# A change to a kernel

A Trainium2 kernel in Tile for eight cores. Each change is traced through the code before it is run; then its result is given, and at the end why.

## The inputs

From the reference program:

~~~python
D_MODEL = 1024
BATCH = 1
SEQ = 1024
DEPTH = 1
MIX_WIDTH = D_MODEL
POOL_CH = D_MODEL // 4
POOL_GROUPS = 4
POOL_GROUP_DIM = POOL_CH // POOL_GROUPS
POOL_WINDOWS = (2, 4, 8, 16)
CONV_CH = D_MODEL // 4
DW_CONV_LEN = 31
MEM_TOKENS = 256
MEM_HEADS = 4
MEM_CH = D_MODEL // 2
MEM_HEAD_DIM = MEM_CH // MEM_HEADS
IN_PROJ_WIDTH = POOL_CH + 2 * CONV_CH + MEM_CH
N_EXPERTS = 64
TOP_K = 8
EXPERT_DIM = D_MODEL // 4
SHARED_DIM = D_MODEL // 4
ROUTED_SCALE = 2.5
MOE_BLOCK = 128
LN_EPS = 1e-5
DEEPNORM_ALPHA = float((2 * DEPTH) ** 0.25)
DEEPNORM_BETA = float((8 * DEPTH) ** -0.25)
kernel_name = "hymba_pool_conformer_memattn_moe_deepnorm"
_drawn_inputs = setup_float32
def setup_float32(seed: int = 0) -> dict:
    key = jax.random.key(0)
    ks = jax.random.split(key, 26)
    f32 = jnp.float32
    nrm = lambda k, shape, scale: jax.random.normal(k, shape, f32) * scale
    L = DEPTH
    return {
        "x": nrm(ks[0], (BATCH, SEQ, D_MODEL), 1.0),
        "mem": nrm(ks[1], (BATCH, MEM_TOKENS, D_MODEL), 1.0),
        "w_in": nrm(ks[2], (L, D_MODEL, IN_PROJ_WIDTH), D_MODEL ** -0.5),
        "w_pool": nrm(ks[3], (L, POOL_GROUPS, POOL_GROUP_DIM, POOL_GROUP_DIM), POOL_GROUP_DIM ** -0.5),
        "pool_scale": 1.0 + nrm(ks[4], (L, POOL_CH), 0.02),
        "w_dw": nrm(ks[5], (L, DW_CONV_LEN, CONV_CH), DW_CONV_LEN ** -0.5),
        "b_dw": nrm(ks[6], (L, CONV_CH), 0.02),
        "conv_norm_g": 1.0 + nrm(ks[7], (L, CONV_CH), 0.02),
        "conv_norm_b": nrm(ks[8], (L, CONV_CH), 0.02),
        "w_kv": nrm(ks[9], (L, D_MODEL, 2 * MEM_CH), D_MODEL ** -0.5),
        "w_out": nrm(ks[10], (L, MIX_WIDTH, D_MODEL), MIX_WIDTH ** -0.5 * DEEPNORM_BETA),
        "ln1_g": 1.0 + nrm(ks[11], (L, D_MODEL), 0.02),
        "ln1_b": nrm(ks[12], (L, D_MODEL), 0.02),
        "w_router": nrm(ks[13], (L, D_MODEL, N_EXPERTS), D_MODEL ** -0.5),
        "router_bias": nrm(ks[14], (L, N_EXPERTS), 0.01),
        "w_gate": nrm(ks[15], (L, N_EXPERTS, D_MODEL, EXPERT_DIM), D_MODEL ** -0.5),
        "w_up": nrm(ks[16], (L, N_EXPERTS, D_MODEL, EXPERT_DIM), D_MODEL ** -0.5),
        "w_down": nrm(ks[17], (L, N_EXPERTS, EXPERT_DIM, D_MODEL), EXPERT_DIM ** -0.5 * DEEPNORM_BETA),
        "w_gate_sh": nrm(ks[18], (L, D_MODEL, SHARED_DIM), D_MODEL ** -0.5),
        "w_up_sh": nrm(ks[19], (L, D_MODEL, SHARED_DIM), D_MODEL ** -0.5),
        "w_down_sh": nrm(ks[20], (L, SHARED_DIM, D_MODEL), SHARED_DIM ** -0.5 * DEEPNORM_BETA),
        "ln2_g": 1.0 + nrm(ks[21], (L, D_MODEL), 0.02),
        "ln2_b": nrm(ks[22], (L, D_MODEL), 0.02),
        "mem_norm_g": 1.0 + nrm(ks[23], (D_MODEL,), 0.02),
        "mem_norm_b": nrm(ks[24], (D_MODEL,), 0.02),
    }
def setup_float32(seed=0):
    import zlib
    import numpy as np
    out = dict(_drawn_inputs(seed))
    spreads = {}
    factors = {'pool_scale': 10.256,
     'b_dw': 3.132,
     'conv_norm_g': 12.042,
     'conv_norm_b': 11.91,
     'ln2_g': 20.662,
     'ln2_b': 21.341,
     'mem_norm_g': 8.0,
     'mem_norm_b': 10.68}
    for name, (base, spread) in spreads.items():
        noise = np.random.default_rng([zlib.crc32(name.encode()), seed]).standard_normal(out[name].shape)
        drawn = base * np.exp(spread * noise) if base else spread * noise
        out[name] = __import__('jax').numpy.asarray(drawn.astype(out[name].dtype))
    for name, factor in factors.items():
        out[name] = (out[name] * factor).astype(out[name].dtype)
    return out
def setup_inputs():
    return {k: jnp.asarray(v).astype(jnp.bfloat16) for k, v in setup_float32(0).items()}
~~~

## The kernel

This version passes the check below. Parts that the changes do not touch are left out, as marked.

~~~python
import numpy as np
import ml_dtypes
import concourse.bass as bass
from concourse import mybir
from concourse.libnrt import PhysicalAddress, get_dma_mask_from_physical, logical_to_physical_core_id
F32 = mybir.dt.float32
F16 = mybir.dt.float16
BF = mybir.dt.bfloat16
U32 = mybir.dt.uint32
I32 = mybir.dt.int32
ALU = mybir.AluOpType
ACTF = mybir.ActivationFunctionType
AX = mybir.AxisListType
ALL8 = ("core_a", "core_b", "hbm")
GROUPS = [list(range(8))]
ALPHA = float(2 ** 0.25)
EPS = 1e-5
CAP = 128
NX = 8
NL = 2
NU = 2
NP = 8 + NX + NL
def input_shard_spec():
    return {"w_kv": (None, None, ALL8)}
def _consts():
    c16 = np.zeros((128, 736), np.float16)
    c16[:, 0:128] = np.eye(128)
    c16[:, 128:256] = np.arange(CAP)[None, :] + 1
    c16[:, 320:448] = CAP
    c16[0:64, 448:512] = np.triu(np.ones((64, 64)), 1)
    c16[0:64, 512] = np.arange(64)
    c16[:, 513] = 1.0
    c16[:, 520:528] = np.arange(8)[None, :] * 128 + np.arange(128)[:, None] + 1
    c16[:, 528:535] = (np.arange(7)[None, :] + 1) * CAP
    c16[:, 544:672] = np.triu(np.ones((128, 128)))
    e = np.arange(64)
    c16[0:64, 515] = e % 8
    c16[0:64, 672:736] = (e[:, None] // 8 == e[None, :] // 8) & (e[:, None] < e[None, :])
    p16 = np.zeros((8, 128, 1032), np.float16)
    p32 = np.zeros((8, 128, 16), np.float32)
    for c in range(8):
        t0 = 128 * c
        for g, w in enumerate((2, 4, 8, 16)):
            lo = w // 2
            hi = w - 1 - lo
            for t in range(128):
                a, b = max(t0 + t - lo, 0), min(t0 + t + hi + 1, 1024)
                for s in range(a, b):
                    v = 1.0 / (b - a) - (1.0 if s == t0 + t else 0.0)
                    r = s - t0
                    if 0 <= r < 128:
                        p16[c, r, g * 128 + t] = v
                    elif r < 0:
                        p16[c, r + 16, 520 + g * 128 + t] = v
                    else:
                        p16[c, r - 128 + 16, 520 + g * 128 + t] = v
        for j in range(8):
            p16[c, 8 * c + j, 512 + j] = 1.0
        p32[c, 0:64, 12] = e // 8 == c
        p32[c, :, 10] = 0.0 if c == 0 else 1.0
        p32[c, :, 11] = 0.0 if c == 7 else 1.0
        p32[c, :, 1:9] = 8 * np.arange(8)[None, :] + c
        p32[c, :, 9] = 1024 + np.arange(128) + 1
    cbf = np.zeros((128, 256), ml_dtypes.bfloat16)
    cbf[:, 0:128] = np.eye(128)
    cbf[:, 128:256] = 1.0
    return c16, p16, p32, cbf
def kernel(tc, ins, outs):
# ... lines 69 to 71 left out
    V, S, G, T, SP = nc.vector, nc.scalar, nc.gpsimd, nc.tensor, nc.sync
# ... lines 73 to 80 left out
    with ExitStack() as es:
        dram = es.enter_context(tc.tile_pool(name="dram", bufs=1, space=bass.MemoryType.DRAM))
        cp = es.enter_context(tc.sbuf_pool(name="cp", bufs=1))
        wp = es.enter_context(tc.sbuf_pool(name="wp", bufs=1))
        pt = es.enter_context(tc.psum_pool(name="pt", bufs=2))
        pm = es.enter_context(tc.psum_pool(name="pm", bufs=3))
        pa = es.enter_context(tc.psum_pool(name="pa", bufs=3))
        def PT(shape, dt=F16):
            return pt.tile(shape, dt, name="t", tag="t")
        def PM(shape, dt=F32):
            return pm.tile(shape, dt, name="m", tag="m")
        def PA(shape, dt=F32):
            return pa.tile(shape, dt, name="a", tag="a")
        def keep(n, cols=512):
            w = PM([128, 512])
            for _ in range(n):
                T.matmul(w[:, 0:cols], ibf, wd_s[:, 0, 0:cols], start=True, stop=True)
        xall = dram.tile([1024, 1024], F16, name="xall")
        part = dram.tile([1152, 1024], BF, name="part")
        aid = cp.tile([128, 2, 128], F16, name="aid")
        c16 = cp.tile([128, 736], F16, name="c16")
        cbf = cp.tile([128, 256], BF, name="cbf")
        p16 = cp.tile([128, 1032], F16, name="p16")
        own = cp.tile([64, 8], F16, name="own")
        p32 = cp.tile([128, 16], F32, name="p32")
        x1 = cp.tile([128, 1024], F16, name="x1")
        pw = cp.tile([128, 4], F32, name="pw")
        wg_e = wp.tile([128, 8, 8, 512], BF, name="wg_e")
        wd_e = wp.tile([128, 8, 2, 1024], BF, name="wd_e")
        wg_s = wp.tile([128, 8, 512], BF, name="wg_s")
        wd_s = wp.tile([128, 2, 1024], BF, name="wd_s")
        hTs = cp.tile([128, 2, 128], F16, name="hTs")
        ln2g = cp.tile([128, 1024], BF, name="ln2g")
        ln2b = cp.tile([128, 1024], BF, name="ln2b")
        ident = c16[:, 0:128]
        iota1 = c16[:, 128:256]
        ibf = cbf[:, 0:128]
        onesbf = cbf[:, 128:256]
        zero = wg_e[:, 4, 0:2, :].rearrange("p k c -> p (k c)")
        V.memset(zero[:], 0.0)
        V.memset(pw[:], -0.5)
        def rstd_of(dst, var_ap, n):
            G.tensor_tensor(dst, var_ap, pw[:, 0:n], ALU.pow)
        with tc.sbuf_pool(name="ap", bufs=1) as ap:
            win = ap.tile([128, 8, 1280], BF, name="win")
            diag = wg_e[:, 6:8].rearrange("p e k c -> p (e k c)")[:, 0:7936].rearrange("p (a k c) -> p a k c", a=2, k=31)
            vecs = ap.tile([2, 128], BF, name="vecs")
            vT = ap.tile([128, 2], BF, name="vT")
            kvg = wd_e[:, 6:8].rearrange("p e t c -> p (e t c)").bitcast(F16).rearrange("p (r f) -> p r f", r=8)
            kvs = ap.tile([128, 512], F16, name="kvs")
            mstk = ExitStack()
            m1 = mstk.enter_context(tc.sbuf_pool(name="m1", bufs=1))
            mem_sb = m1.tile([128, 2, 1024], BF, name="mem_sb")
            wkv = m1.tile([128, 8, 128], BF, name="wkv")
            x_sb = ap.tile([128, 1024], BF, name="x_sb")
            xh = ap.tile([32, 1024], BF, name="xh")
            wout = ap.tile([128, 8, 1024], BF, name="wout")
            wdw = ap.tile([31, 256], BF, name="wdw")
            bdw = ap.tile([1, 256], BF, name="bdw")
            cng = ap.tile([128, 256], BF, name="cng")
            cnb = ap.tile([128, 256], BF, name="cnb")
            wpl = ap.tile([128, 2, 128], BF, name="wpl")
            ln1g = ap.tile([128, 1024], BF, name="ln1g")
            ln1b = ap.tile([128, 1024], BF, name="ln1b")
            wr = ap.tile([128, 8, 64], BF, name="wr")
            rb = ap.tile([128, 64], BF, name="rb")
            V.memset(vecs[:], 0.0)
            rows = wg_e[0:1, 5, :, :].rearrange("p k c -> p (k c)").rearrange("p (i f) -> p i f", i=4)
            gbm = ap.tile([128, 2, 8], BF, name="gbm")
# ... lines 150 to 155 left out
            depth = [3]
            def paced(out_, in_, probe):
                if len(landed) >= depth[0]:
                    SP.reg_load(thr, landed[-depth[0]])
                SP.dma_start(out=out_, in_=in_)
                landed.append(probe.bitcast(I32))
            def load_expert(ev, wgt, wdt, which=(0, 1, 2), eng=None):
                for i in which:
                    dst = wdt if i == 2 else wgt[:, :, i * 256:(i + 1) * 256]
                    src = (wgd, wud, wdd)[i][:, bass.ds(ev, 1), :, :].rearrange("p o k c -> p (o k) c")
                    if eng is not None:
                        eng.dma_start(out=dst, in_=src)
                        landed.append(dst[0:1, 0, 0:2].bitcast(I32))
                        continue
                    for q in range(4):
                        if i == 2:
                            sl = (slice(None), slice(q // 2, q // 2 + 1), slice(512 * (q % 2), 512 * (q % 2) + 512))
                        else:
                            sl = (slice(None), slice(2 * q, 2 * q + 2), slice(None))
                        paced(dst[sl], src[sl], dst[sl][0:1, 0, 0:2])
            def zeros(i):
                n = 2 if i < 4 else 1
                SP.dma_start(out=part[256 * i:256 * i + 128 * n, :].rearrange("(a p) f -> p a f", p=128),
                             in_=zero[:].unsqueeze(1).to_broadcast([128, n, 1024]))
                pass
# ... lines 181 to 199 left out
            SP.dma_start(out=bdw[:], in_=ins["b_dw"][0:1, :])
            def load_wout(c):
                paced(wout[:, 2 * c:2 * c + 2, :], wout_v[:, 2 * c:2 * c + 2, :], wout[0:1, 2 * c, 0:2])
            def load_wpl(g):
                r0 = 64 * (g % 2)
                SP.dma_start(out=wpl[r0:r0 + 64, g // 2, r0:r0 + 64], in_=ins["w_pool"][0, g])
# ... lines 206 to 234 left out
            ET = mybir.EngineType
            pe_order = ExitStack()
            pe_order.enter_context(tc.manual_schedule(engines={ET.PE}))
            memT = m1.tile([128, 8, 256], BF, name="memT")
            prod = m1.tile([128, 8, 128], F32, name="prod")
            gwh = m1.tile([128, 8, 128], F16, name="gwh")
            gwl = m1.tile([128, 8, 128], F16, name="gwl")
# ... lines 242 to 253 left out
            stm = m1.tile([128, 2, 2, 6], F32, name="stm")
            mvm = m1.tile([128, 2, 4], F32, name="mvm")
            dgm = m1.tile([128, 4, 128], F32, name="dgm")
            onef = m1.tile([128, 128], F32, name="onef")
            idf = m1.tile([128, 128], F32, name="idf")
# ... lines 259 to 272 left out
            wdT = ap.tile([128, 2, 32], F32, name="wdT")
            V.tensor_scalar(wdT[:, :, 0:31], wps[:, :, 0:31], 0.5, None, ALU.mult)
            xT = ap.tile([128, 8, 160], BF, name="xT")
            xhT = ap.tile([128, 8, 32], BF, name="xhT")
# ... lines 277 to 298 left out
            t0 = m1.tile([128, 256], F32, name="t0")
            t1 = prod[:, 0:2, :].rearrange("p a b -> p (a b)")
            cbs = ap.tile([128, 2], F32, name="cbs")
# ... lines 302 to 312 left out
            with tc.collective(replica_groups=GROUPS, shared_outs=[kvg], sems=1) as cc:
                inc = cc.remote_dma_broadcast_einops(kvg, kvs[:], remote_sem=cc.sems[0], repeat="R p f -> S p R f")
                cc.wait_inc(cc.sems[0], inc, acquire=[kvg])
            mstk.close()
            astk = ExitStack()
            a2 = astk.enter_context(tc.sbuf_pool(name="a2", bufs=1, reuse_waits="tile"))
            def taps(ct):
                for k in range(31):
                    if k % 5 in (0, 2):
                        S.activation(diag[:, ct, k, :], ibf, ACTF.Copy, scale=wdT[:, ct, k:k + 1])
                    elif k % 10 == 4:
                        G.tensor_scalar(diag[:, ct, k, :], ibf, wdT[:, ct, k:k + 1], None, ALU.mult)
                    else:
                        V.tensor_scalar(diag[:, ct, k, :], ibf, wdT[:, ct, k:k + 1], None, ALU.mult)
            glu = ap.tile([128, 2, 160], F16, name="glu")
            for ct in range(2):
# ... lines 329 to 334 left out
                th = ap.tile([128, 160], F32, name="th", tag="th", bufs=2)
# ... lines 336 to 343 left out
            qh = ap.tile([128, 4, 128], F16, name="qh")
            ql = ap.tile([128, 4, 128], F16, name="ql")
            S.copy(qh[:], qps[:])
            V.tensor_tensor(ql[:], qps[:], qh[:], ALU.subtract)
            uo = ap.tile([128, 256], F16, name="uo")
            uh = ap.tile([32, 256], F16, name="uh")
# ... lines 350 to 365 left out
            vsb = a2.tile([128, 4, 2, 128], F16, name="vsb")
            nm = ap.tile([128, 4], F32, name="nm")
            den = ap.tile([128, 4], F32, name="den")
            rden = ap.tile([128, 4], F32, name="rden")
            pe = a2.tile([128, 4, 256], F32, name="pe")
            pn = a2.tile([128, 4, 256], F16, name="pn")
            pTs = a2.tile([128, 4, 2, 128], F16, name="pTs")
            mxT = ap.tile([128, 8, 128], F16, name="mxT")
            sc_ = 128.0 ** -0.5
            def scores(hp):
                sp_ = PM([128, 2, 256])
                for hh in range(2):
# ... lines 378 to 391 left out
            def ln_stats(src_list, name):
                st6 = ap.tile([128, len(src_list), 6], F32, name="st6" + name)
                mv = ap.tile([128, 4], F32, name="mv" + name)
                for i, s_ in enumerate(src_list):
                    V.bn_stats(st6[:, i, :], s_)
                V.bn_aggr(mv[:, 0:2], st6[:].rearrange("p a b -> p (a b)"))
                V.tensor_scalar(mv[:, 2:3], mv[:, 1:2], EPS, None, ALU.add)
                rstd_of(mv[:, 3:4], mv[:, 2:3], 1)
                return mv
# ... lines 401 to 415 left out
            yl = a2.tile([128, 256], F32, name="yl")
            V.scalar_tensor_tensor(yl[:], cv[:], mv[:, 0:1], cng[:], ALU.subtract, ALU.mult)
            V.scalar_tensor_tensor(yl[:], yl[:], mv[:, 3:4], cnb[:], ALU.mult, ALU.add)
            yth = a2.tile([128, 256], F32, name="yth")
            S.activation(yth[:], yl[:], ACTF.Tanh, scale=0.5)
            yc = ap.tile([128, 256], F16, name="yc")
# ... lines 422 to 433 left out
            dT = ap.tile([128, 2, 128], F16, name="dT")
# ... lines 435 to 452 left out
            for i, t_ in enumerate((ln1g, ln1b)):
                for n in range(2):
                    bps = PM([128, 512])
                    T.matmul(bps[:], onesbf[0:1, :], rows[:, i, n * 512:(n + 1) * 512], start=True, stop=True)
                    S.copy(t_[:, n * 512:(n + 1) * 512], bps[:])
            def project(cs):
                for c in cs:
                    for n in range(2):
                        T.matmul(mp[n][:], mxT[:, c, :], wout[:, c, n * 512:(n + 1) * 512], start=False, stop=False)
# ... lines 462 to 467 left out
            for n in range(2):
                for c in (2, 3):
                    T.matmul(mp[n][:], mxT[:, c, :], wout[:, c, n * 512:(n + 1) * 512], start=False, stop=(c == 3))
            for i, t_ in enumerate((ln2g, ln2b)):
                for n in range(2):
                    bps = PM([128, 512])
                    T.matmul(bps[:], onesbf[0:1, :], rows[:, 2 + i, n * 512:(n + 1) * 512], start=True, stop=True)
                    S.copy(t_[:, n * 512:(n + 1) * 512], bps[:])
            keep(8)
            r1 = a2.tile([128, 1024], F32, name="r1")
            rb2 = a2.tile([128, 64], F32, name="rb2")
# ... lines 479 to 483 left out
            gTa = cp.tile([64, 8, 386], F16, name="gTa")
            with tc.collective(replica_groups=GROUPS, shared_outs=[xall[:], gTa[:]], sems=3) as cc:
# ... lines 486 to 501 left out
                rt = a2.tile([128, 6, 64], F32, name="rt")
                rs_ = a2.tile([128, 12], F32, name="rs_")
                gt = a2.tile([128, 64], F16, name="gt")
                mk = a2.tile([128, 64], F16, name="mk")
# ... lines 506 to 516 left out
                snd = a2.tile([64, 386], F16, name="snd")
# ... lines 518 to 532 left out
                sgs = a2.tile([128, 256], F32, name="sgs")
                hs = a2.tile([128, 256], F16, name="hs")
# ... lines 535 to 545 left out
                pool_order.close()
                cc.wait_inc(cc.sems[1], inc2, acquire=[gTa[:]])
                cc.wait_inc(cc.sems[0], inc0, acquire=[xall[:, 0:512]])
                cc.wait_inc(cc.sems[2], inc1, acquire=[xall[:, 512:1024]])
            pe_order.close()
            astk.close()
        rp = es.enter_context(tc.sbuf_pool(name="rp", bufs=1))
        rec = [rp.tile([128, 8, 512], BF, name="rec%d" % n) for n in range(2)]
        fst = ExitStack()
        with ExitStack() as bs:
            bp = bs.enter_context(tc.sbuf_pool(name="bp", bufs=1, reuse_waits="tile"))
            b2 = bs.enter_context(tc.sbuf_pool(name="b2", bufs=2, reuse_waits="tile"))
            b3 = bs.enter_context(tc.sbuf_pool(name="b3", bufs=3, reuse_waits="tile"))
            b6 = bs.enter_context(tc.sbuf_pool(name="b6", bufs=6, reuse_waits="tile"))
            b4 = bs.enter_context(tc.sbuf_pool(name="b4", bufs=4, reuse_waits="tile"))
            cc = fst.enter_context(tc.collective(replica_groups=GROUPS, shared_outs=[rec[0][:], rec[1][:]], sems=2))
            off = bp.tile([64, 2, 8], F32, name="off")
            selo = bp.tile([64, 8, NP], F16, name="selo")
            sel = bp.tile([64, NP], F16, name="sel")
            Psel = bp.tile([128, 8, NP], F32, name="Psel")
            TG = bp.tile([128, 8, NP, 2], F16, name="TG")
            ejs = bp.tile([1, NX + NL + 1], I32, name="ejs")
            def selo_of(lo, hi):
                n = hi - lo
                V.tensor_tensor(selo[:, :, lo:hi], off[:, 1, :].unsqueeze(2).to_broadcast([64, 8, n]),
                                sel[:, lo:hi].unsqueeze(1).to_broadcast([64, 8, n]), ALU.mult)
            def tables(lo, hi):
                n = hi - lo
                psl = PM([128, 8, 2, n])
                for tt in range(8):
                    T.matmul(psl[:, tt, 0, :], gTa[:, tt, 128:256], sel[:, lo:hi], start=True, stop=False)
                    T.matmul(psl[:, tt, 0, :], gTa[:, tt, 256:384], selo[:, tt, lo:hi], start=False, stop=True)
                    T.matmul(psl[:, tt, 1, :], gTa[:, tt, 0:128], sel[:, lo:hi], start=True, stop=True)
                return psl
            def onehot(i):
                R = b2.tile([128, 8, CAP], F16, name="R")
                for tt in range(8):
                    V.tensor_scalar(R[:, tt, :], iota1, Psel[:, tt, i:i + 1], None, ALU.is_equal)
                return R
            def index(i, R, pre=False):
                tb = PM([CAP, 2])
                wk = PM([128, 512]) if i in (0, 1) else None
                for tt in range(8):
                    if wk is not None and (i, tt) != (0, 0):
                        T.matmul(wk[:, 0:128], ibf, wd_s[:, 0, 0:128], start=True, stop=True)
                    T.matmul(tb[:], R[:, tt, :], TG[:, tt, i, :], start=(tt == 0), stop=(tt == 7))
                gi = b6.tile([CAP, 1], U32, name="gi")
                si = b6.tile([CAP, 1], U32, name="si")
                zf = b6.tile([CAP, 2], F32, name="zf")
                V.tensor_scalar(gi[:], tb[:, 0:1], -1.0, 0.0, ALU.add, ALU.max)
                V.tensor_scalar(zf[:, 0:1], tb[:, 0:1], 0.0, p32[:, 9:10], ALU.is_equal, ALU.mult)
                V.scalar_tensor_tensor(si[:], tb[:, 0:1], -1.0, zf[:, 0:1], ALU.add, ALU.add)
                V.tensor_copy(zf[:, 1:2], tb[:, 1:2])
                xg = bp.tile([CAP, 1024], F16, name="xgp") if pre else b4.tile([CAP, 1024], F16, name="xg")
                if pre:
                    return xg, si, zf, gi
                fetch(xg, gi)
                return xg, si, zf, gi
            def fetch(xg, gi):
                G.indirect_dma_start(out=xg[:], out_offset=None, in_=xall[:, :],
                                     in_offset=bass.IndirectOffsetOnAxis(ap=gi[:, 0:1], axis=0))
            ers = {}
            def weights(i):
                if i < 8:
                    return wg_e[:, i], wd_e[:, i]
                if i >= 8 + NX:
                    er = ers[i]
                    return (wg_e[:, bass.ds(er, 1), :, :].rearrange("p o k c -> p (o k) c"),
                            wd_e[:, bass.ds(er, 1), :, :].rearrange("p o k c -> p (o k) c"))
                wgt = b2.tile([128, 8, 512], BF, name="wgx")
                wdt = b2.tile([128, 2, 1024], BF, name="wdx")
                load_expert(SP.value_load(ejs[0:1, i - 8:i - 7], min_val=0, max_val=63), wgt, wdt[:])
                return wgt[:], wdt[:]
            def xpose(xg, pieces=1):
                ps = PT([128, 8, CAP])
                for k in range(8):
                    T.transpose(ps[:, k, :], xg[:, k * 128:(k + 1) * 128], ident)
                xgT = b2.tile([128, 8, CAP], F16, name="xgT")
                n = 8 // pieces
                for k in range(0, 8, n):
                    S.copy(xgT[:, k:k + n, :], ps[:, k:k + n, :])
                return xgT
            def hidden_t(xgT, wg, xg):
                H = PM([128, 512])
                for k in range(8):
                    T.matmul(H[:], xgT[:, k, :], wg[:, k, :], start=(k == 0), stop=(k == 7))
                    if k == 3:
                        nxt = xpose(xg)
                sg = b2.tile([128, 2, CAP], F32, name="sg")
                sgv = sg[:].rearrange("p a b -> p (a b)")
                S.activation(sgv, H[:, 0:256], ACTF.Silu)
                hh = b2.tile([128, 256], F16, name="hh")
                V.tensor_tensor(hh[:], sgv, H[:, 256:512], ALU.mult)
                return hh, nxt
            def flip(hh):
                ps = PT([128, 2, 128])
                for t in range(2):
                    T.transpose(ps[:, t, :], hh[:, t * 128:(t + 1) * 128], ident)
                hT = b2.tile([128, 2, CAP], F16, name="hTf")
                S.copy(hT[:], ps[:])
                return hT
            def hidden(xgT, wg, mid=None):
                gp = PM([128, 2, CAP])
                up = PM([128, 2, CAP])
                for j in range(2):
                    for k in range(8):
                        T.matmul(gp[:, j, :], wg[:, k, j * 128:(j + 1) * 128], xgT[:, k, :], start=(k == 0), stop=(k == 7))
                sg = b2.tile([128, 2, CAP], F32, name="sg")
                S.activation(sg[:], gp[:], ACTF.Silu)
                if mid:
                    mid[0] = flip(mid[0])
                for j in range(2):
                    for k in range(8):
                        T.matmul(up[:, j, :], wg[:, k, 256 + j * 128:384 + j * 128], xgT[:, k, :], start=(k == 0), stop=(k == 7))
                hT = b2.tile([128, 2, CAP], BF, name="hT")
                if mid:
                    down(*mid)
                V.tensor_tensor(hT[:], sg[:], up[:], ALU.mult)
                return hT
            def down(hT, wd, zf, si, psum=None):
                y = b3.tile([CAP, 1024], BF, name="y")
                for n in range(2):
                    yp = (psum or PA)([CAP, 512])
                    for t in range(2):
                        T.matmul(yp[:], hT[:, t, :], wd[:, t, n * 512:(n + 1) * 512], start=(t == 0), stop=(t == 1))
                    if n == 0:
                        V.tensor_scalar(y[:, 0:512], yp[:], zf[:, 1:2], None, ALU.mult)
                    else:
                        S.activation(y[:, 512:1024], yp[:], ACTF.Copy, scale=zf[:, 1:2])
                G.indirect_dma_start(out=part[:, :], out_offset=bass.IndirectOffsetOnAxis(ap=si[:, 0:1], axis=0),
                                     in_=y[:], in_offset=None, compute_op=ALU.add)
            def extras():
                cnt = bp.tile([64, 8], F32, name="cnt")
                kk = bp.tile([64, 8], F32, name="kk")
                xe = bp.tile([64, 2], F16, name="xe")
                NT = NX + NL
                V.tensor_copy(cnt[:, 0:1], off[:, 0, 7:8])
                V.tensor_scalar(kk[:, 0:7], c16[0:64, 528:535], cnt[:, 0:1], 0.0, ALU.is_lt, ALU.add, accum_out=cnt[:, 1:2])
                V.tensor_copy(xe[:, 0:1], cnt[:, 1:2])
                V.tensor_tensor(cnt[:, 7:8], cnt[:, 1:2], p32[0:64, 12:13], ALU.mult)
                yield
                slp = PM([64, 1])
                T.matmul(slp[:], c16[0:64, 672:736], xe[:, 0:1], start=True, stop=True)
                V.tensor_copy(cnt[:, 2:3], slp[:])
                V.tensor_scalar(cnt[:, 4:5], cnt[:, 2:3], -1.0, float(NL), ALU.mult, ALU.add)
                V.tensor_scalar(cnt[:, 4:5], cnt[:, 4:5], 0.0, cnt[:, 1:2], ALU.max, ALU.min)
                V.tensor_tensor(cnt[:, 5:6], cnt[:, 1:2], cnt[:, 4:5], ALU.subtract)
                V.tensor_copy(xe[:, 1:2], cnt[:, 5:6])
                yield
                stp = PM([64, 1])
                T.matmul(stp[:], c16[0:64, 448:512], xe[:, 1:2], start=True, stop=True)
                V.tensor_copy(cnt[:, 6:7], stp[:])
                dj = bp.tile([64, NT], F32, name="dj")
                aj = bp.tile([64, NT], F32, name="aj")
                b1 = bp.tile([64, NT], F16, name="b1")
                V.tensor_scalar(dj[:, 0:NX], p32[0:64, 1:1 + NX], cnt[:, 6:7], None, ALU.subtract)
                V.tensor_scalar(dj[:, NX:NT], c16[0:64, 128:128 + NL], -1.0, cnt[:, 2:3], ALU.add, ALU.subtract)
                V.tensor_scalar(aj[:], dj[:], 0.0, None, ALU.is_ge)
                V.scalar_tensor_tensor(sel[:, 8:8 + NX], dj[:, 0:NX], cnt[:, 5:6], aj[:, 0:NX], ALU.is_lt, ALU.mult)
                V.scalar_tensor_tensor(sel[:, 8 + NX:NP], dj[:, NX:NT], cnt[:, 7:8], aj[:, NX:NT], ALU.is_lt, ALU.mult)
                V.tensor_scalar(dj[:, 0:NX], dj[:, 0:NX], cnt[:, 4:5], None, ALU.add)
                V.scalar_tensor_tensor(b1[:], dj[:], 1.0, sel[:, 8:NP], ALU.add, ALU.mult)
                yield
                bjp = PM([128, 2 * NT + 1])
                T.matmul(bjp[:, 0:NT], c16[0:64, 320:448], b1[:], start=True, stop=True)
                T.matmul(bjp[0:1, NT:NT + NX], c16[0:64, 512:513], sel[:, 8:8 + NX], start=True, stop=True)
                T.matmul(bjp[0:1, NT + NX:2 * NT], c16[0:64, 515:516], sel[:, 8 + NX:NP], start=True, stop=True)
                T.matmul(bjp[0:1, 2 * NT:2 * NT + 1], c16[0:64, 513:514], xe[:, 1:2], start=True, stop=True)
                bjs = bp.tile([128, NT], F32, name="bjs")
                V.tensor_copy(ejs[:], bjp[0:1, NT:2 * NT + 1])
                V.tensor_copy(bjs[:], bjp[:, 0:NT])
                selo_of(8, NP)
                yield
                psl = tables(8, NP)
                V.tensor_tensor(Psel[:, :, 8:NP], psl[:, :, 0, :], bjs[:].unsqueeze(1).to_broadcast([128, 8, NT]), ALU.subtract)
                V.tensor_copy(TG[:, :, 8:NP, 1], psl[:, :, 1, :])
                yield
            with tc.manual_schedule(engines={ET.PE, ET.Pool, ET.DVE, ET.Activation, ET.SP}):
                order = [*range(7), 16, 7, 17, 8, 9, 10]
                NF = len(order) - 1
# ... lines 726 to 733 left out
                tabs = [index(0, onehot(0))]
                R = onehot(1)
# ... lines 736 to 739 left out
                for e in range(3, 8):
                    load_expert(pid * 8 + e, wg_e[:, e], wd_e[:, e])
                tabs.append(index(1, R))
                R = onehot(2)
                keep(2)
                xT_ = xpose(tabs[0][0], 2)
                keep(2)
                tabs.append(index(2, R))
                ex = extras()
                next(ex)
                held = None
                for i in range(NF):
                    wg, wd = weights(order[i])
                    new = [order[p] for p in range(i + 3, min(i + 4, NF))]
                    R = [onehot(p) for p in new]
# ... lines 755 to 765 left out
                    if i == NF - 1:
                        f = [PA([128, 512]), PA([128, 512])]
                        for i_ in range(2):
                            T.matmul(f[0][:], aid[:, i_, :], x1[:, 0:512], start=(i_ == 0), stop=False)
                        down(h, wd, tabs[i][2], tabs[i][1], PM)
                    elif not late:
                        down(h, wd, tabs[i][2], tabs[i][1])
                    if i < 4:
                        next(ex)
                tabs.append(index(order[NF], onehot(order[NF]), True))
                for n in range(2):
                    ns = slice(n * 512, (n + 1) * 512)
                    for i in range(2 * (1 - n), 2):
                        T.matmul(f[n][:], aid[:, i, :], x1[:, ns], start=(i == 0), stop=False)
                    for t in range(2):
                        T.matmul(f[n][:], hTs[:, t, :], wd_s[:, t, ns], start=False, stop=False)
            nxr = nc.values_load(ejs[0:1, NX + NL:NX + NL + 1], min_val=0, max_val=64)
            def more(j):
                if j >= NX:
                    return
                with tc.If(nxr > 8 * j):
                    landed.clear()
                    xg, si, zf, gi = tabs[NF] if j == NU else index(8 + j, onehot(8 + j))
                    if j == NU:
                        fetch(xg, gi)
                    wg, wd = weights(8 + j)
                    down(hidden(xpose(xg), wg), wd, zf, si, PM)
                    more(j + 1)
            more(NU)
        with tc.sbuf_pool(name="fp", bufs=1) as fp:
            warm = PM([128, 512])
            for i in range(11):
                T.matmul(warm[:], ibf, wd_s[:, 0, 0:512], start=True, stop=True)
            inc = [cc.remote_dma_broadcast_einops(rec[n][:], part[0:1024, n * 512:(n + 1) * 512], remote_sem=cc.sems[n],
                                                  rearrange="R (S p) f -> S p R f") for n in range(2)]
            for n in range(2):
                cc.wait_inc(cc.sems[n], inc[n], acquire=[rec[n][:]])
            fst.close()
            oall = [fp.tile([128, 8, 512], BF, name="oall%d" % n) for n in range(2)]
            fin = ExitStack()
            cc = fin.enter_context(tc.collective(replica_groups=GROUPS, shared_outs=[oall[0][:], oall[1][:]], sems=2))
            st6 = fp.tile([128, 2, 6], F32, name="st6f")
            mv = fp.tile([128, 4], F32, name="mvf")
            r2 = fp.tile([128, 1024], F32, name="r2")
            ob = fp.tile([128, 1024], BF, name="ob")
            for n in range(2):
                ns = slice(n * 512, (n + 1) * 512)
                for r in range(8):
                    T.matmul(f[n][:], ibf, rec[n][:, r, :], start=False, stop=(r == 7))
                V.bn_stats(st6[:, n, :], f[n][:])
            V.bn_aggr(mv[:, 0:2], st6[:].rearrange("p a b -> p (a b)"))
            V.tensor_scalar(mv[:, 2:3], mv[:, 1:2], EPS, None, ALU.add)
            rstd_of(mv[:, 3:4], mv[:, 2:3], 1)
            for n in range(2):
                ns = slice(n * 512, (n + 1) * 512)
                with tc.manual_schedule(engines={ET.DVE}):
                    V.scalar_tensor_tensor(r2[:, ns], f[n][:], mv[:, 0:1], ln2g[:, ns], ALU.subtract, ALU.mult)
                    V.scalar_tensor_tensor(ob[:, ns], r2[:, ns], mv[:, 3:4], ln2b[:, ns], ALU.mult, ALU.add)
            for arm in tc.SwitchCoreId([mybir.EngineType.Pool, mybir.EngineType.SP]):
# ... lines 825 to 829 left out
                for n in range(2):
                    cc.remote_dma(oall[n][:, me, :], ob[:, n * 512:(n + 1) * 512], remote_sem=cc.sems[n],
                                  pid=dst.pnc, routing_id=dst.rid, dma_engine_mask=masks[me])
                if me == 0:
                    for n in range(2):
                        cc.wait_inc(cc.sems[n], sum(bin(m).count("1") for m in masks), acquire=[oall[n][:]])
                    for n in range(2):
                        SP.dma_start(out=out[0].rearrange("(r p) f -> p r f", p=128)[:, :, n * 512:(n + 1) * 512], in_=oall[n][:])
            fin.close()
~~~

## The check

Each version is built for the chip and then run in the instruction-level simulator with its race detector on. The run must end, and the outputs must be finite and agree with the reference within bounds. A version can fail by a data race, a semaphore race, a deadlock, NaN or inf, wrong values, a read of memory that it has not written, or a refusal by the build. The simulator fills memory that was never written with NaN and refuses most reads of bytes that still belong to an earlier tile. Tile gives a tile its slot at its first write; tiles of one tag take their slots in the order in which the code first writes them, while other ready work may be reordered; a deadlock over slots is found when the kernel is built.

## Change 1, to the kernel above

~~~diff
--- before.py
+++ after.py
@@ -20,6 +20,9 @@
 NL = 2
 NU = 2
 NP = 8 + NX + NL
+NQ = 4
+RW = 128 // NQ
+CW = 1024 // NQ
 def input_shard_spec():
     return {"w_kv": (None, None, ALL8)}
 def _consts():
@@ -91,6 +94,8 @@
             return pm.tile(shape, dt, name="m", tag="m")
         def PA(shape, dt=F32):
             return pa.tile(shape, dt, name="a", tag="a")
+        def block(t, c):
+            return t[:, 128 - RW - RW * c:256 - RW - RW * c]
         def keep(n, cols=512):
             w = PM([128, 512])
             for _ in range(n):
@@ -110,8 +115,13 @@
         wg_s = wp.tile([128, 8, 512], BF, name="wg_s")
         wd_s = wp.tile([128, 2, 1024], BF, name="wd_s")
         hTs = cp.tile([128, 2, 128], F16, name="hTs")
-        ln2g = cp.tile([128, 1024], BF, name="ln2g")
-        ln2b = cp.tile([128, 1024], BF, name="ln2b")
+        ln2g = cp.tile([128, CW], BF, name="ln2g")
+        ln2b = cp.tile([128, CW], BF, name="ln2b")
+        hsel = cp.tile([1, 256 - RW], BF, name="hsel")
+        epc = cp.tile([128, 1], F32, name="epc")
+        G.memset(hsel[:], 0.0)
+        G.memset(hsel[:, 128 - RW:128], 1.0)
+        G.memset(epc[:], EPS)
         ident = c16[:, 0:128]
         iota1 = c16[:, 128:256]
         ibf = cbf[:, 0:128]
@@ -469,11 +479,11 @@
                 for c in (2, 3):
                     T.matmul(mp[n][:], mxT[:, c, :], wout[:, c, n * 512:(n + 1) * 512], start=False, stop=(c == 3))
             for i, t_ in enumerate((ln2g, ln2b)):
-                for n in range(2):
-                    bps = PM([128, 512])
-                    T.matmul(bps[:], onesbf[0:1, :], rows[:, 2 + i, n * 512:(n + 1) * 512], start=True, stop=True)
-                    S.copy(t_[:, n * 512:(n + 1) * 512], bps[:])
-            keep(8)
+                bps = PM([128, CW])
+                for n in range(NQ):
+                    T.matmul(bps[:], block(hsel, n), rows[:, 2 + i, n * CW:(n + 1) * CW], start=(n == 0), stop=(n == NQ - 1))
+                S.copy(t_[:], bps[:])
+            keep(9)
             r1 = a2.tile([128, 1024], F32, name="r1")
             rb2 = a2.tile([128, 64], F32, name="rb2")
             G.tensor_scalar(rb2[:], rb[:], 2.0, None, ALU.mult)
@@ -499,6 +509,7 @@
                 lg = PM([128, 64])
                 for k in range(8):
                     T.matmul(lg[:], x1T[:, k, :], wr[:, k, :], start=(k == 0), stop=(k == 7))
+                keep(4)
                 rt = a2.tile([128, 6, 64], F32, name="rt")
                 rs_ = a2.tile([128, 12], F32, name="rs_")
                 gt = a2.tile([128, 64], F16, name="gt")
@@ -550,7 +561,10 @@
             pe_order.close()
             astk.close()
         rp = es.enter_context(tc.sbuf_pool(name="rp", bufs=1))
-        rec = [rp.tile([128, 8, 512], BF, name="rec%d" % n) for n in range(2)]
+        selp = rp.tile([128, NQ, 256 - RW], F16, name="selp")
+        loc = rp.tile([128, 1024], F16, name="loc")
+        Bm = rp.tile([128, 128], F32, name="Bm")
+        rec = [rp.tile([128, 8, CW], BF, name="rec%d" % n) for n in range(NQ)]
         fst = ExitStack()
         with ExitStack() as bs:
             bp = bs.enter_context(tc.sbuf_pool(name="bp", bufs=1, reuse_waits="tile"))
@@ -558,7 +572,7 @@
             b3 = bs.enter_context(tc.sbuf_pool(name="b3", bufs=3, reuse_waits="tile"))
             b6 = bs.enter_context(tc.sbuf_pool(name="b6", bufs=6, reuse_waits="tile"))
             b4 = bs.enter_context(tc.sbuf_pool(name="b4", bufs=4, reuse_waits="tile"))
-            cc = fst.enter_context(tc.collective(replica_groups=GROUPS, shared_outs=[rec[0][:], rec[1][:]], sems=2))
+            cc = fst.enter_context(tc.collective(replica_groups=GROUPS, shared_outs=[r_[:] for r_ in rec], sems=NQ))
             off = bp.tile([64, 2, 8], F32, name="off")
             selo = bp.tile([64, 8, NP], F16, name="selo")
             sel = bp.tile([64, NP], F16, name="sel")
@@ -584,10 +598,9 @@
                 return R
             def index(i, R, pre=False):
                 tb = PM([CAP, 2])
-                wk = PM([128, 512]) if i in (0, 1) else None
                 for tt in range(8):
-                    if wk is not None and (i, tt) != (0, 0):
-                        T.matmul(wk[:, 0:128], ibf, wd_s[:, 0, 0:128], start=True, stop=True)
+                    if i in (0, 1) and (i, tt) != (0, 0):
+                        more_local(1)
                     T.matmul(tb[:], R[:, tt, :], TG[:, tt, i, :], start=(tt == 0), stop=(tt == 7))
                 gi = b6.tile([CAP, 1], U32, name="gi")
                 si = b6.tile([CAP, 1], U32, name="si")
@@ -616,8 +629,8 @@
                 wdt = b2.tile([128, 2, 1024], BF, name="wdx")
                 load_expert(SP.value_load(ejs[0:1, i - 8:i - 7], min_val=0, max_val=63), wgt, wdt[:])
                 return wgt[:], wdt[:]
-            def xpose(xg, pieces=1):
-                ps = PT([128, 8, CAP])
+            def xpose(xg, pieces=1, psum=None):
+                ps = (psum or PT)([128, 8, CAP], F16)
                 for k in range(8):
                     T.transpose(ps[:, k, :], xg[:, k * 128:(k + 1) * 128], ident)
                 xgT = b2.tile([128, 8, CAP], F16, name="xgT")
@@ -720,6 +733,21 @@
                 V.tensor_tensor(Psel[:, :, 8:NP], psl[:, :, 0, :], bjs[:].unsqueeze(1).to_broadcast([128, 8, NT]), ALU.subtract)
                 V.tensor_copy(TG[:, :, 8:NP, 1], psl[:, :, 1, :])
                 yield
+            def local():
+                for n in range(2):
+                    for c in range(4):
+                        lo = slice(c * 128, (c + 1) * 128)
+                        gl = slice(n * 512 + c * 128, n * 512 + (c + 1) * 128)
+                        for i in range(2):
+                            yield T.matmul(L[n][:, lo], aid[:, i, :], x1[:, gl], start=(i == 0), stop=False)
+                        for t in range(2):
+                            yield T.matmul(L[n][:, lo], hTs[:, t, :], wd_s[:, t, gl], start=False, stop=(t == 1))
+            def more_local(n):
+                for _ in range(n):
+                    next(lgen, None)
+            def placed(q):
+                for c in range(NQ):
+                    T.matmul(F[q], block(selp[:, q, :], c), loc[:, c * CW:(c + 1) * CW], start=(c == 0), stop=False)
             with tc.manual_schedule(engines={ET.PE, ET.Pool, ET.DVE, ET.Activation, ET.SP}):
                 order = [*range(7), 16, 7, 17, 8, 9, 10]
                 NF = len(order) - 1
@@ -731,6 +759,8 @@
                 psl = tables(0, 8)
                 V.tensor_copy(Psel[:, :, 0:8], psl[:, :, 0, :])
                 V.tensor_copy(TG[:, :, 0:8, 1], psl[:, :, 1, :])
+                L = [PA([128, 512]), PA([128, 512])]
+                lgen = local()
                 tabs = [index(0, onehot(0))]
                 R = onehot(1)
                 SP.reg_load(thr, R[0:1, 3, 0:2].bitcast(I32))
@@ -741,12 +771,21 @@
                     load_expert(pid * 8 + e, wg_e[:, e], wd_e[:, e])
                 tabs.append(index(1, R))
                 R = onehot(2)
-                keep(2)
+                more_local(8)
                 xT_ = xpose(tabs[0][0], 2)
-                keep(2)
+                more_local(9)
                 tabs.append(index(2, R))
+                for n in range(2):
+                    S.copy(loc[:, n * 512:(n + 1) * 512], L[n][:])
                 ex = extras()
                 next(ex)
+                G.memset(selp[:], 0.0)
+                G.tensor_copy(selp[:, :, 128 - RW:128], ident.rearrange("p (q r) -> p q r", q=NQ))
+                G.tensor_tensor(Bm[:, 0:64], ident[:, 0:64], ident[:, 64:128], ALU.add)
+                G.tensor_tensor(Bm[:, 0:32], Bm[:, 0:32], Bm[:, 32:64], ALU.add)
+                G.tensor_scalar(Bm[:, 0:32], Bm[:, 0:32], 0.25, None, ALU.mult)
+                G.tensor_copy(Bm[:, 32:64], Bm[:, 0:32])
+                G.tensor_copy(Bm[:, 64:128], Bm[:, 0:64])
                 held = None
                 for i in range(NF):
                     wg, wd = weights(order[i])
@@ -764,21 +803,17 @@
                         tabs.append(index(p, R_))
                     held = [h, wd, tabs[i][2], tabs[i][1]] if late else None
                     if i == NF - 1:
-                        f = [PA([128, 512]), PA([128, 512])]
-                        for i_ in range(2):
-                            T.matmul(f[0][:], aid[:, i_, :], x1[:, 0:512], start=(i_ == 0), stop=False)
+                        F = [PA([128, CW])[:]]
+                        placed(0)
                         down(h, wd, tabs[i][2], tabs[i][1], PM)
                     elif not late:
                         down(h, wd, tabs[i][2], tabs[i][1])
                     if i < 4:
                         next(ex)
                 tabs.append(index(order[NF], onehot(order[NF]), True))
-                for n in range(2):
-                    ns = slice(n * 512, (n + 1) * 512)
-                    for i in range(2 * (1 - n), 2):
-                        T.matmul(f[n][:], aid[:, i, :], x1[:, ns], start=(i == 0), stop=False)
-                    for t in range(2):
-                        T.matmul(f[n][:], hTs[:, t, :], wd_s[:, t, ns], start=False, stop=False)
+                for q in range(1, NQ):
+                    F.append((PA([128, CW]) if q < 3 else PT([128, CW], F32))[:])
+                    placed(q)
             nxr = nc.values_load(ejs[0:1, NX + NL:NX + NL + 1], min_val=0, max_val=64)
             def more(j):
                 if j >= NX:
@@ -789,50 +824,70 @@
                     if j == NU:
                         fetch(xg, gi)
                     wg, wd = weights(8 + j)
-                    down(hidden(xpose(xg), wg), wd, zf, si, PM)
+                    down(hidden(xpose(xg, psum=PM), wg), wd, zf, si, PM)
                     more(j + 1)
             more(NU)
         with tc.sbuf_pool(name="fp", bufs=1) as fp:
-            warm = PM([128, 512])
-            for i in range(11):
-                T.matmul(warm[:], ibf, wd_s[:, 0, 0:512], start=True, stop=True)
-            inc = [cc.remote_dma_broadcast_einops(rec[n][:], part[0:1024, n * 512:(n + 1) * 512], remote_sem=cc.sems[n],
-                                                  rearrange="R (S p) f -> S p R f") for n in range(2)]
-            for n in range(2):
-                cc.wait_inc(cc.sems[n], inc[n], acquire=[rec[n][:]])
+            S.activation(fp.tile([128, 1], F32, name="sq0")[:], epc[:], ACTF.Sqrt)
+            keep(6)
+            pv = part[0:1024, :].rearrange("(s q p) (c f) -> q s c p f", q=NQ, p=RW, c=NQ)
+            inc = [cc.remote_dma_broadcast_einops(rec[q][:], pv[q], remote_sem=cc.sems[q],
+                                                  rearrange="R S c p f -> S (c p) R f") for q in range(NQ)]
+            for q in range(NQ):
+                cc.wait_inc(cc.sems[q], inc[q], acquire=[rec[q][:]])
             fst.close()
-            oall = [fp.tile([128, 8, 512], BF, name="oall%d" % n) for n in range(2)]
+            oall = [fp.tile([128, 8, CW], BF, name="oall%d" % q) for q in range(NQ)]
             fin = ExitStack()
-            cc = fin.enter_context(tc.collective(replica_groups=GROUPS, shared_outs=[oall[0][:], oall[1][:]], sems=2))
-            st6 = fp.tile([128, 2, 6], F32, name="st6f")
-            mv = fp.tile([128, 4], F32, name="mvf")
-            r2 = fp.tile([128, 1024], F32, name="r2")
-            ob = fp.tile([128, 1024], BF, name="ob")
-            for n in range(2):
-                ns = slice(n * 512, (n + 1) * 512)
+            cc = fin.enter_context(tc.collective(replica_groups=GROUPS, shared_outs=[o_[:] for o_ in oall], sems=NQ))
+            st6 = fp.tile([128, NQ, 6], F32, name="st6f")
+            mv = fp.tile([128, NQ, 2], F32, name="mvf")
+            mc = fp.tile([128, NQ, 4], F32, name="mcf")
+            r2 = fp.tile([128, NQ, CW], F32, name="r2")
+            ob = fp.tile([128, NQ, CW], BF, name="ob")
+            cps = [None] * NQ
+            def gather_sum(q):
                 for r in range(8):
-                    T.matmul(f[n][:], ibf, rec[n][:, r, :], start=False, stop=(r == 7))
-                V.bn_stats(st6[:, n, :], f[n][:])
-            V.bn_aggr(mv[:, 0:2], st6[:].rearrange("p a b -> p (a b)"))
-            V.tensor_scalar(mv[:, 2:3], mv[:, 1:2], EPS, None, ALU.add)
-            rstd_of(mv[:, 3:4], mv[:, 2:3], 1)
-            for n in range(2):
-                ns = slice(n * 512, (n + 1) * 512)
-                with tc.manual_schedule(engines={ET.DVE}):
-                    V.scalar_tensor_tensor(r2[:, ns], f[n][:], mv[:, 0:1], ln2g[:, ns], ALU.subtract, ALU.mult)
-                    V.scalar_tensor_tensor(ob[:, ns], r2[:, ns], mv[:, 3:4], ln2b[:, ns], ALU.mult, ALU.add)
+                    T.matmul(F[q], ibf, rec[q][:, r, :], start=False, stop=(r == 7))
+            def stats(q):
+                V.bn_stats(st6[:, q, :], F[q])
+                V.bn_aggr(mv[:, q, :], st6[:, q, :])
+                V.scalar_tensor_tensor(mv[:, q, 1:2], mv[:, q, 0:1], mv[:, q, 0:1], mv[:, q, 1:2], ALU.mult, ALU.add)
+            def merge(q):
+                cps[q] = PM([128, 2])
+                T.matmul(cps[q][:], Bm[:], mv[:, q, :], start=True, stop=True)
+            def centre(q):
+                V.tensor_copy(mc[:, q, 0:2], cps[q][:])
+                V.scalar_tensor_tensor(mc[:, q, 2:3], mc[:, q, 0:1], mc[:, q, 0:1], mc[:, q, 1:2], ALU.mult, ALU.subtract)
+                V.tensor_scalar(mc[:, q, 2:3], mc[:, q, 2:3], 0.0, None, ALU.min)
+                S.activation(mc[:, q, 3:4], mc[:, q, 2:3], ACTF.Sqrt, bias=epc[:], scale=-1.0)
+                V.scalar_tensor_tensor(r2[:, q, :], F[q], mc[:, q, 0:1], ln2g[:], ALU.subtract, ALU.mult)
+            def finish(q):
+                V.reciprocal(mc[:, q, 3:4], mc[:, q, 3:4])
+                V.scalar_tensor_tensor(ob[:, q, :], r2[:, q, :], mc[:, q, 3:4], ln2b[:], ALU.mult, ALU.add)
+            with tc.manual_schedule(engines={ET.DVE, ET.PE, ET.Activation}):
+                gather_sum(0)
+                stats(0)
+                for q in range(NQ):
+                    if q + 1 < NQ:
+                        gather_sum(q + 1)
+                    merge(q)
+                    centre(q)
+                    if q + 1 < NQ:
+                        stats(q + 1)
+                    finish(q)
             for arm in tc.SwitchCoreId([mybir.EngineType.Pool, mybir.EngineType.SP]):
                 base = arm.logical - arm.logical % 8
                 phys = [logical_to_physical_core_id(base + r, arm.node_id_4, trn_type="TRN2") for r in range(8)]
                 masks = [get_dma_mask_from_physical(p, phys[0]) for p in phys]
                 me = arm.logical % 8
                 dst = PhysicalAddress.from_phys(phys[0], node_id=arm.node_id_4)
-                for n in range(2):
-                    cc.remote_dma(oall[n][:, me, :], ob[:, n * 512:(n + 1) * 512], remote_sem=cc.sems[n],
+                for q in range(NQ):
+                    cc.remote_dma(oall[q][:, me, :], ob[:, q, :], remote_sem=cc.sems[q],
                                   pid=dst.pnc, routing_id=dst.rid, dma_engine_mask=masks[me])
                 if me == 0:
-                    for n in range(2):
-                        cc.wait_inc(cc.sems[n], sum(bin(m).count("1") for m in masks), acquire=[oall[n][:]])
-                    for n in range(2):
-                        SP.dma_start(out=out[0].rearrange("(r p) f -> p r f", p=128)[:, :, n * 512:(n + 1) * 512], in_=oall[n][:])
+                    ov = out[0].rearrange("(r q p) (c f) -> q c p r f", q=NQ, p=RW, c=NQ)
+                    for q in range(NQ):
+                        cc.wait_inc(cc.sems[q], sum(bin(m).count("1") for m in masks), acquire=[oall[q][:]])
+                        for c in range(NQ):
+                            SP.dma_start(out=ov[q, c], in_=oall[q][RW * c:RW * c + RW])
             fin.close()
~~~

### Trace

1. Diff, in order.
 - Constants NQ=4, RW=32, CW=256.
 - `block(t, c)`: a 128-column window.
 - `ln2g`/`ln2b` shrink to [128,256]. New cp tiles `hsel` [1,224] and `epc`, written by Pool memsets.
 - ln2 broadcast goes through `hsel` into one PM bank. `keep(8)` becomes `keep(9)`, and `keep(4)` follows the router matmul.
 - rp gains `selp`, `loc`, `Bm`. `rec` becomes four [128,8,256]; the collective has 4 semaphores.
 - `index` drops `wk` and calls `more_local`. `xpose` gains `psum`.
 - `local`, `more_local`, `placed` are new. `L` takes two PA slots; `F` takes three PA and one PT.
 - `more` transposes into PM.
 - Tail: quarter exchange, per-quarter statistics merged by `Bm`, four sends, sixteen output DMAs.

2. Window arithmetic. `t[:, 128 - RW - RW * c:256 - RW - RW * c]` gives 96:224 for c=0, 64:192 for c=1, 0:128 for c=3; width 224 covers all. The ones of `hsel` sit at 96:128, so in window c they are output rows 32c..32c+31. `bps` row 32c+r thus becomes `rows[2+i, 256c+f]`, the other blocks adding zero. Start is only on n=0, which writes all 128 rows; n=1..3 accumulate. Operands are bf16 on partition 0, and both memsets precede the read. ln2g[32c+r, f] = g[256c+f].

3. `keep(4)` with `lg` live: does it starve PM? `lg` holds one of three slots and `w` a second. `w` has no reader and is released after its PE writes; the waiting read of `lg` does not depend on it. Partly left-out lines surround this (between `lg` and `snd`), but nothing printed holds a third slot in a circle.

4. Does `local` finish before `S.copy(loc...)`? It yields 2·4·(2+2) = 32 matmuls. Calls: `index(0)` advances 7 (tt=1..7), `index(1)` 8, then 8, then 9: 32 in all. An exhausted generator would be harmless through `next(lgen, None)`, but here both L tiles are exactly complete before the copies.

5. Four groups share one L bank. The Trainium skill (PSUM page) states that a first-matmul flag clears the written-bits of the whole bank on the quadrants written, not the data. Column block 0 runs i=0 (start), i=1, t=0, t=1 before block 1 issues its start; a finished block is never accumulated again. The interleaved `tb` matmuls are in a PM bank, so their starts cannot touch L. Block sums are alpha·x1 plus shared expert, at columns `n*512 + c*128`. Right.

6. PA slots. L[0], L[1] occupy two of three; `S.copy` to `loc` precedes the loop, so the first `down` with PA waits at most on copies whose inputs are already issued. No `down` sits between L and the copies in the printed lines. At i=NF-1, F[0] takes a PA slot while `down(..., PM)` is used; after the loop F[1], F[2] take the other two once earlier `yp` tiles are read. F[3] takes one PT slot, after the last loop transposes. All four remain live to the tail: does later code ask for PA, or for more than one PT? `more` passes PM to both `xpose` and `down`, and `hidden` there has no `mid`, so no `flip`. None does.

7. PM inside `more`: `tb`, `ps`, `gp`, `up`, two `yp`, in that order, three slots. `tb` is read by DVE before `xg` is fetched, `ps` is copied before `gp` needs `xgT`, and `gp` and `up` are consumed by Silu and the multiply before `yp`. At most three are live. `PM([128,8,128], F16)` is 2048 bytes, one bank.

8. `placed(q)`. `selp[:, q, 96:128]` holds identity columns 32q..32q+31, so F[q][32c+r, f] = loc[32q+r, 256c+f]. Start is on c=0 and covers all 128 rows; later c and the eight `rec` matmuls accumulate. Writers: Pool memset and copy for `selp`, ACT for `loc`, both before the loop, with Tile ordering PE behind them. fp16 for `loc` carries finer rounding than the bf16 output. F banks meet no other start in between.

9. `Bm`. First add: 1 where p%64 = m for m<64. Second: 1 where p%32 = m for m<32. Scaled by 0.25 and copied to 32:64, then 64:128. Result 0.25 where p%32 = m%32. Pool touches only SBUF, all on the same partitions, so the cross-core hazard in the GPSIMD page does not arise. `G.tensor_scalar` in place is element by element.

10. SBUF in the expert phase. wp 110592; printed cp about 14944; rp 1792+2048+512+16384 = 20736; bp about 4000; b2 37888; b3 6144; b6 576; b4 8192. Sum about 203072 bytes against about 208 KiB. Nearly 10 KB remains, and cp itself shrank by roughly 2.6 KB, so the earlier phase has more room too.

11. Exchange. Row s·128+32q+p, column 256c+f maps to pv[q][s,c,p,f]. Pattern `R S c p f -> S (c p) R f` sends it to core s, partition 32c+p, slot R: the layout of F[q]. Old pattern prepended R likewise, so five names fit four source dims plus R. One question remains: in DRAM c steps 256 elements and p steps 1024, which do not merge into one stride. The destination keeps partition as one dim 0, while the source would need c and p separately. Whether the builder's helper splits this is not printed; the Trainium skill does not say. No fault can be shown, but it stays the main uncertainty.

12. Waits: each `cc.sems[q]` gets only `inc[q]` and guards only `rec[q]`; four semaphores are declared for both collectives. The acquires precede `fst.close()`, as before. No semaphore serves two quarters.

13. Statistics. `bn_aggr` gives mean and variance over 256 columns; the next line makes mean²+var. `Bm` averages the four blocks: mean and E[x²] over 1024. `mc[2]` = mean²−E[x²] clamped to ≤0; Sqrt with scale −1 and bias EPS gives a positive root; the reciprocal is on VectorE. r2 = (F−mean)·g and ob = r2·rstd+b. Each instruction has at most one PSUM tensor input, and the fp32 scalars are [128,1]. No NaN source appears.

14. Manual order in the tail. PE: gather 0, gather 1, merge 0, gather 2, merge 1, gather 3, merge 2, merge 3. DVE: stats 0, centre 0, stats 1, finish 0, and so on. merge q waits for stats q, which needs gather q, issued earlier. centre q needs merge q; ACT root q needs centre's clamp; finish q waits for the root. The fourth `cps` waits for cps[0], read in centre 0. No circle. `sq0` has no reader and needs none.

15. Output. Each `ob[:, q, :]` is [128,256] to `oall[q][:, me, :]`; core 0 waits per quarter for the sum of the mask bits. `ov[q, c]` is [32,8,256], rows r·128+32q+p, columns 256c+f, from partitions 32c..32c+31. Sixteen disjoint DMAs cover 1024×1024, each after the wait for its quarter.

16. No demonstrated fault. The riskiest new access is the `(c p)` send of `pv[q]`; its mapping is closed by `F[q], block(selp[:, q, :], c), loc[:, c * CW:(c + 1) * CW]`, which uses the same layout, with a build refusal as the residual risk. The forecast is a pass.

Verdict before the run: it passes the check (chance of passing: 77 in 100).

### Result

The version passed the check.

## Why change 1 passed

A near version deadlocked:

~~~text
concourse.bass_interp.DeadlockException: Deadlock detected!
Tile t_2438 (needed by I-2405, BassTileConditionalBlock from kernel.py::821) is waiting for a slot of tag 't' (without tag= or offset=, a tile's tag is its name) of pool 'pt' (bufs=2); only 1 of that tag's slots is held (by t_2385), but this control-flow block can't start until as many are free as its body uses.
If the tiles on a line above must be live at the same time, raise bufs= for their tag or give some of them another tag.
Core 0, ins I-3099, BassTilePoolBoundary (release boundary of pool b4) from kernel.py::569 deadlocked waiting for instruction I-2559, InstMatmult from kernel.py::635 to complete in instruction I-3099
[cut]
~~~

From that version to this one:

~~~diff
--- before.py
+++ after.py
@@ -630,6 +630,6 @@
                 load_expert(SP.value_load(ejs[0:1, i - 8:i - 7], min_val=0, max_val=63), wgt, wdt[:])
                 return wgt[:], wdt[:]
-            def xpose(xg, pieces=1):
-                ps = PT([128, 8, CAP])
+            def xpose(xg, pieces=1, psum=None):
+                ps = (psum or PT)([128, 8, CAP], F16)
                 for k in range(8):
                     T.transpose(ps[:, k, :], xg[:, k * 128:(k + 1) * 128], ident)
@@ -825,5 +825,5 @@
                         fetch(xg, gi)
                     wg, wd = weights(8 + j)
-                    down(hidden(xpose(xg), wg), wd, zf, si, PM)
+                    down(hidden(xpose(xg, psum=PM), wg), wd, zf, si, PM)
                     more(j + 1)
             more(NU)
~~~

The place most likely to break is PSUM slots around the runtime blocks. `F.append((PA([128, CW]) if q < 3 else PT([128, CW], F32))[:])` leaves four accumulators live until the tail: three fill pool `pa` (bufs=3) and the fourth holds one of the two slots of tag `t` in pool `pt`. Then `with tc.If(nxr > 8 * j):` opens, with the F tiles still waiting for the `rec` matmuls after it.

The near version kept `down(hidden(xpose(xg), wg), wd, zf, si, PM)`, so the block's body drew tiles from tag `t`, one in each nested `more`. Its message states the rule: the block "can't start until as many are free as its body uses"; "only 1 of that tag's slots is held (by t_2385)". The holder is F[3]: `placed(q)` writes it before the block, the tail still has to read it, and the message counts only one held slot. F[3] is freed only after the tail, which follows the block, so the circle closes.

This version passes `psum=PM` through `ps = (psum or PT)([128, 8, CAP], F16)`. With `tb`, `gp`, `up` and `yp` also from PM, the body uses neither `pt` nor `pa`, and PM has no accumulator held across the block.

On a chip. No chip run of this version is shown, and a pass in the simulator leaves that open.

The trace in hindsight. The forecast was right. Steps 6 and 7 decided it: four F tiles live to the tail, and a body of `more` that asks only for PM. Step 6 asked whether code needs "more than one PT"; by the message one held slot already blocked the near version, because a conditional block needs its body's slots free before it starts.

Step 10's sums hold on a recount: `selp` is 4·224·2 = 1792, `loc` 2048, `Bm` 512 and `rec` 4·8·256·2 = 16384, together 20736. Its "bp about 4000" holds as well: TG is 8·18·2·2 = 576, Psel 576, selo 288 and `xgp` 2048, and the small tiles bring the pool to 3840 bytes before padding.

Step 11 rested on an unprinted helper; the pass settles that the build accepts `(c p)`. Step 3 rested partly on left-out lines.

To carry over. When a change keeps PSUM tiles live across a Tile conditional block, compare the free slots of each tag with what the block's body uses, because, as the message puts it, the block "can't start until as many are free as its body uses".
